# A change to a kernel

A Trainium2 kernel in raw Bass. Each change is traced through the code before it is run; then its result is given, and at the end why.

## The inputs

From the reference program:

~~~python
D_MODEL = 1024
BATCH = 1
SEQ = 256
DEPTH = 1
GDN_HEADS = 8
GDN_DK = 128
GDN_DV = 128
GDN_CONV = 4
GDN_CHUNK = 64
MLA_HEADS = 8
MLA_Q_RANK = 384
MLA_KV_RANK = 256
MLA_NOPE = 128
MLA_ROPE = 64
MLA_V = 128
ROPE_THETA = 10000.0
Q_BLOCK = 128
D_FF = 2816
FFN_CONV = 3
EPS = 1e-6
SPLIT_SIZES = (
    3 * GDN_HEADS * GDN_DK if GDN_DK == GDN_DV else 2 * GDN_HEADS * GDN_DK + GDN_HEADS * GDN_DV,
    GDN_HEADS * GDN_DV,
    GDN_HEADS,
    GDN_HEADS,
    MLA_Q_RANK,
    MLA_KV_RANK,
    MLA_ROPE,
    D_MODEL,
    D_MODEL,
)
D_IN = sum(SPLIT_SIZES)
SSD_EXPAND = 2
SSD_D_INNER = SSD_EXPAND * D_MODEL
SSD_HEAD_DIM = 64
SSD_N_HEADS = SSD_D_INNER // SSD_HEAD_DIM
SSD_N_GROUPS = 4
SSD_D_STATE = 128
SSD_CONV = 4
SSD_CHUNK = 128
SSD_CONV_DIM = SSD_D_INNER + 2 * SSD_N_GROUPS * SSD_D_STATE
ATT_HEAD_DIM = 64
ATT_N_HEADS = D_MODEL // ATT_HEAD_DIM
ATT_N_KV = 4
ATT_WINDOW = 128
ATT_BLOCK = 128
ATT_SCALE = ATT_HEAD_DIM ** -0.5
ROPE_THETA_2 = 500000.0
def setup_inputs(seed=0):
    out = dict(first_inputs(seed))
    for name, value in second_inputs(seed + 1).items():
        if name != "x":
            out[name + "_2"] = value
    return out
def setup_inputs(seed=0):
    import zlib
    import numpy as np
    out = dict(_drawn_inputs(seed))
    spreads = {}
    factors = {'mla_q_norm_g': 5.277,
     'mla_kv_norm_g': 2.962,
     'conv_b_2': 3.19,
     'ssd_norm_g_2': 3.843,
     'q_norm_g_2': 7.802,
     'k_norm_g_2': 8.0,
     'sinks_2': 52.976,
     'norm2_g_2': 2.867,
     'b_router_group_2': 7.979,
     'b_router_expert_2': 5.308}
    for name, (base, spread) in spreads.items():
        noise = np.random.default_rng([zlib.crc32(name.encode()), seed]).standard_normal(out[name].shape)
        drawn = base * np.exp(spread * noise) if base else spread * noise
        out[name] = __import__('jax').numpy.asarray(drawn.astype(out[name].dtype))
    for name, factor in factors.items():
        out[name] = (out[name] * factor).astype(out[name].dtype)
    return out
~~~

## The kernel

This version passes the check below. Parts that the changes do not touch are left out, as marked.

~~~python
from contextlib import ExitStack
import numpy as np
import concourse.bass as bass
from concourse import mybir
F32 = mybir.dt.float32
I32 = mybir.dt.int32
U32 = mybir.dt.uint32
ALU = mybir.AluOpType
ACT = mybir.ActivationFunctionType
AX = mybir.AxisListType
P = 128
SEQ = 256
TT = SEQ // P
D = 1024
KD = D // P
# ... lines 16 to 19 left out
LEVELS = 7
# ... lines 21 to 23 left out
D_FF = 2816
KF = D_FF // P
# ... lines 26 to 39 left out
assert GROUPS >= 2 * SEQ // CAP
RING = 6
SLOT = 2048
COLS = dict(norm_mix=8, conv_qkv=96, gdn_norm=1, mla_q=3, mla_kv=2, norm_ffn=8, conv_ffn=132,
# ... lines 44 to 51 stand in the diff
        out[name] = (at, n)
        at += n
    return out, at
# ... lines 55 to 60 stand in the diff
         + [("w_qkv", i, 2048) for i in (8, 9, 10, 11)] + [("w_o_mla", i, 2048) for i in range(4)]
         + [("w_gates", i, 2048) for i in range(8)] + [("w_o_gdn", i, 2048) for i in range(4)]
         + [("w_out", i, 2048) for i in range(4)]
         + [("w_up", i, 2048) for i in range(22)] + [("w_down", i, 1408) for i in range(16)]
         + [("w_xbc2", i, 2048) for i in range(12)] + [("w_z2", i, 2048) for i in range(8)]
         + [("w_att2", i, 2048) for i in range(6)] + [("w_gates2", i, 2048) for i in range(8)]
         + [("w_ssd_out2", i, 2048) for i in range(8)] + [("w_attn_out2", i, 2048) for i in range(4)]
         + [("w_out2", i, 2048) for i in range(4)])
# ... lines 69 to 74 left out
def build(nc, A, out):
    ctx = ExitStack()
    with ctx:
        sems = {}
        def S(name):
            if name not in sems:
                sems[name] = ctx.enter_context(nc.semaphore(name))
            return sems[name]
# ... lines 83 to 86 left out
        col_sb, row_sb, con_sb = sb("col_sb", [P, NCOL]), sb("row_sb", [P, NROW]), sb("con_sb", [P, NCON])
        w_ab, w_dt, w_rt = sb("w_ab", [P, KD, 16]), sb("w_dt", [P, KD, 32]), sb("w_rt", [P, KD, 72])
        pos_sb = sb("pos_sb", [P, TT], I32)
        xT, hT = sb("xT", [P, KD, SEQ]), sb("hT", [P, KD, SEQ])
        def col(name, i=0, n=1):
            at = COL_AT[name][0] + i
            return col_sb[:, at:at + n]
# ... lines 94 to 99 left out
        ident, upto, before, ones = con("ident"), con("upto"), con("before"), con("ones")
        levels = con("level").rearrange("p (s i) -> p s i", s=LEVELS)
        eps = con("eps")
# ... lines 103 to 113 left out
        sq = sb("sq", [P, 2048])
        qkvT = area(0, 24, SEQ)
        ffT = area(0, KF, SEQ)
        mergedT = area(2048, KD, SEQ)
# ... lines 118 to 149 left out
        merged2T = area(6144, KD, SEQ)
# ... lines 151 to 167 left out
        cv, rs, tmp = (scratch[:, 1024 * n:1024 * n + 1024].rearrange("p (a b) -> p a b", a=2) for n in range(3))
# ... lines 169 to 198 left out
        def bank_free(*key):
            return free_sem[number(*key) % 8]
        def used(*key):
            return number(*key) // 8 + 1
        def counter():
            seen = {}
            def nth(name, more=1):
                seen[name] = seen.get(name, 0) + more
                return seen[name]
# ... lines 208 to 212 left out
        over_slots = [hT[:, :, :].rearrange("p k t -> p (k t)"), sq[:, :], scratch[:, 0:SLOT]]
# ... lines 214 to 226 left out
        def _(pe):
# ... lines 228 to 235 left out
                unit_product.append(None)
                pe.wait_ge(landed[u % RING], 16 * (u // RING + 1))
                return ring[u % RING]
# ... lines 239 to 258 stand in the diff
                unit_read()
            def to_tokens(key, name, src):
                w = take_unit(name).rearrange("p (k n) -> p k n", k=KD)
                b = new(key)
                pe.wait_ge(bank_free(key), used(key) - 1)
                for t in range(TT):
                    for k in range(KD):
                        m = mm(b[:, t * 256:(t + 1) * 256], src[:, k, t * P:(t + 1) * P], w[:, k, :],
# ... lines 267 to 282 stand in the diff
                total = kt * units_per_tile
                for j in range(tiles):
                    for h in range(units_per_tile):
# ... lines 286 to 291 stand in the diff
                for u in range(first, len(unit_product)):
                    unit_product[u] = len(product) - 1
            def half_unit(key, name, src, j):
# ... lines 295 to 297 left out
                w = ring[(len(unit_product) - 1) % RING].rearrange("p (k n) -> p k n", k=KD)
                b = new(key[0], i, j)
                pe.wait_ge(bank_free(key[0], i, j), used(key[0], i, j) - 1)
                for k in range(KD):
# ... lines 302 to 313 stand in the diff
            pe.wait_ge(bank_free("latn"), used("latn") - 1)
            for k in range(KQ):
                mm(b[:, 0:SEQ], ones, sq[:, k * SEQ:(k + 1) * SEQ], start=(k == 0), stop=(k == KQ - 1))
            for k in range(KKV):
                m = mm(b[:, SEQ:2 * SEQ], ones, sq[:, (KQ + k) * SEQ:(KQ + k + 1) * SEQ],
# ... lines 319 to 322 left out
            mm(b[:, 0:SEQ], con("swap"), latT[:, 5, :], start=True, stop=True).then_inc(product_ready, 1)
# ... lines 324 to 326 left out
            mm(b[:, 0:PROB], upto, glog, start=True, stop=True).then_inc(product_ready, 1)
            for i in (5, 6, 7):
                to_features(("qkv", i), "w_qkv", hT)
# ... lines 330 to 351 left out
            for g in range(2):
# ... lines 353 to 355 left out
                mm(b[:, :], con("swap"), cv[:, g, :], start=True, stop=True).then_inc(product_ready, 1)
# ... lines 357 to 435 left out
            for hq in range(2):
                b = new("kt", hq)
                pe.wait_ge(bank_free("kt", hq), used("kt", hq) - 1)
# ... lines 439 to 520 left out
            for q in range(4):
                pe.wait_ge(bank_free("YT", LEVELS - 1, q), used("YT", LEVELS - 1, q))
# ... lines 523 to 531 left out
            for hq in range(2):
                pe.wait_ge(bank_free("kt", hq), used("kt", hq))
# ... lines 534 to 558 left out
            half_unit(("gates", 5), "w_gates", hT, 1)
# ... lines 560 to 572 left out
            half_unit(("gates", 6), "w_gates", hT, 0)
            half_unit(("gates", 6), "w_gates", hT, 1)
            for hp in range(4):
                pe.wait_ge(S("oa_squares"), nth("oa_squares"))
                b = new("oan", hp)
                pe.wait_ge(bank_free("oan", hp), used("oan", hp) - 1)
                mm(b[:, :], ones, sq[:, hp * 512:(hp + 1) * 512], start=True, stop=True).then_inc(product_ready, 1)
            half_unit(("gates", 7), "w_gates", hT, 0)
            half_unit(("gates", 7), "w_gates", hT, 1)
# ... lines 582 to 604 stand in the diff
            def fill2():
                key = next(fills, None)
                if key is not None:
                    to_tokens(key, "w_att2", hT)
# ... lines 609 to 611 left out
            mm(b[:, 0:64], upto, dA, start=True, stop=True).then_inc(product_ready, 1)
            for i in range(12):
                pe.wait_ge(bank_free("xbc", i), used("xbc", i))
            for c in range(TT):
                for j in range(4):
                    b = new("xt", c, j)
                    pe.wait_ge(bank_free("xt", c, j), used("xt", c, j) - 1)
                    for p in range(4):
                        m = nc.tensor.transpose(b[:, p * P:(p + 1) * P], xbcT[:, j * 4 + p, c * P:(c + 1) * P], ident)
# ... lines 621 to 623 left out
            for g in range(SSD_GROUPS):
                m = nc.tensor.transpose(b[:, g * P:(g + 1) * P], xbcT[:, 16 + g, 0:P], ident)
# ... lines 626 to 684 left out
            for j in range(4):
                b = new("qt2", j)
                pe.wait_ge(bank_free("qt2", j), used("qt2", j) - 1)
                for p in range(4):
                    tile, t = j * 2 + p // 2, p % 2
                    m = nc.tensor.transpose(b[:, p * P:(p + 1) * P], qkv_tok[:, t, tile * P:(tile + 1) * P], ident)
                m.then_inc(product_ready, 1)
            for j in range(2):
                b = new("kt2", j)
                pe.wait_ge(bank_free("kt2", j), used("kt2", j) - 1)
                for p in range(4):
                    kv, t = j * 2 + p // 2, p % 2
                    m = nc.tensor.transpose(b[:, p * P:(p + 1) * P], kdup[:, t, kv, :], ident)
# ... lines 698 to 705 left out
            def fill_gates2(h):
                if h % 3 == 1 and h < 15:
                    to_features(("gates2", 3 + h // 3), "w_gates2", hT)
# ... lines 709 to 714 left out
            for i in range(4):
                split_features(("o_ssd", i), "w_ssd_out2", ysT, 16, 1)
            for h in range(A_HEADS):
# ... lines 718 to 729 stand in the diff
                    pe.wait_ge(bank_free("h2t", t * 2 + j), used("h2t", t * 2 + j) - 1)
                    for p in range(4):
                        m = nc.tensor.transpose(b[:, p * P:(p + 1) * P], hT[:, j * 4 + p, t * P:(t + 1) * P], ident)
# ... lines 733 to 737 left out
            mm(b[:, 0:64], ones, oh[:, 0, :], start=True, stop=False)
            mm(b[:, 0:64], ones, oh[:, 1, :], start=False, stop=True)
            mm(b[:, 64:128], before, oh[:, 0, :], start=True, stop=True)
            mm(b[:, 128:192], ones, oh[:, 0, :], start=True, stop=False)
            m = mm(b[:, 128:192], before, oh[:, 1, :], start=False, stop=True)
# ... lines 743 to 746 left out
            mm(b[0:1, 0:P], rtx[:, 512:513], ident, start=True, stop=True).then_inc(product_ready, 1)
            for key, c0 in (("d_row", 384), ("g_row", 388)):
                b = new(key)
                pe.wait_ge(bank_free(key), used(key) - 1)
                for k in range(2):
                    for t in range(TT):
                        m = mm(b[:, k * SEQ + t * P:k * SEQ + (t + 1) * P],
                               rt[:, t, c0 + k:c0 + k + 1].to_broadcast([P, P]), ident, start=True, stop=True)
# ... lines 755 to 783 left out
            def turn(r, n):
# ... lines 785 to 787 left out
                nc.tensor.transpose(b[:, 0:P], hid[:, n, :], ident).then_inc(product_ready, 1)
# ... lines 789 to 846 left out
                out_of_hidden(r, 1)
            for n in range(4):
                scatter(GROUPS - 1, n)
# ... lines 850 to 865 stand in the diff
            def overflow(k, r):
                number_of = sp.value_load(be_row[0:1, r:r + 1], min_val=0, max_val=EXPERTS)
                expert_of = sp.value_load(be_row[0:1, P + r:P + r + 1], min_val=0, max_val=EXPERTS - 1)
                sp.dma_start(over_slots[k], A[KINDS[k]][bass.ds(expert_of, 1), :, :].rearrange("a p n -> (a p) n"),
                             cond=(number_of < EXPERTS)).then_inc(over_landed[k], 16)
            ring0 = 7
            for u, (name, r, e) in enumerate(EXPERT_UNITS):
                if u == 0:
                    sp.wait_ge(product_ready, made("o_swa", 0))
                elif ring0 <= u < ring0 + RING:
                    sp.wait_ge(product_ready, unit_product[U0 - RING + u - ring0] + 1)
                elif u == ring0 + RING:
                    sp.wait_ge(S("merged"), 8)
                elif u >= SLOTS:
                    if u == SLOTS:
                        sp.wait_ge(bank_free("be"), used("be"))
# ... lines 882 to 884 left out
                    sp.wait_ge(product_ready, made(READER[before_name], before_r, 1))
                    if u % OWN == (SLOTS + OWN - 1) % OWN:
                        overflow(KINDS.index(before_name), before_r + 1)
                sp.dma_start(expert_slots[u % SLOTS], A[name][e]).then_inc(expert_landed[u % SLOTS], 16)
            for u in range(len(EXPERT_UNITS), SLOTS + 3 * OWN * (GROUPS - 1), OWN):
                before_name, before_r, _ = EXPERT_UNITS[u - SLOTS]
                sp.wait_ge(product_ready, made(READER[before_name], before_r, 1))
                overflow(KINDS.index(before_name), before_r + 1)
            for n in range(4):
                sp.wait_ge(bank_free("scatter", GROUPS - 1, n), used("scatter", GROUPS - 1, n))
            sp.dma_start(out, xT[:, :, :]).then_inc(S("stored"), 16)
            sp.wait_ge(S("stored"), 16)
        @block.scalar
# ... lines 898 to 907 stand in the diff
                act.wait_ge(bank_free(key), used(key))
                A_(rs[:, 0, 0:SEQ], rs[:, 0, 0:SEQ], ACT.Exp, scale=-0.5).then_inc(S("rs_ready"), 1)
# ... lines 910 to 919 stand in the diff
            A_(sp_e, sp_t, ACT.Exp).then_inc(S("act_step"), 1)
            act.wait_ge(S("act_step"), nth("act_step"))
            A_(sp_e, sp_e, ACT.Ln, bias=ones[:, 0:1]).then_inc(S("sp_out"), 1)
            for i in range(3):
                act.wait_ge(product_ready, made("lat", i))
                A_(latT[:, 2 * i:2 * i + 2, :].rearrange("p k t -> p (k t)"), at("lat", i)[:, :],
                   ACT.Copy).then_inc(bank_free("lat", i), 1)
            for i in range(3):
                act.wait_ge(bank_free("lat", i), used("lat", i))
            A_(sq[:, 0:5 * SEQ], latT[:, 0:5, :].rearrange("p k t -> p (k t)"), ACT.Square)\
                .then_inc(S("lat_squares"), 1)
            act.wait_ge(product_ready, made("latn"))
            A_(rs[:, 0, 0:SEQ], at("latn")[:, 0:SEQ], ACT.Ln, bias=eps, scale=1.0 / Q_RANK)
            A_(rs[:, 0, SEQ:512], at("latn")[:, SEQ:512], ACT.Ln, bias=eps, scale=1.0 / KV_RANK).then_inc(bank_free("latn"), 1)
            act.wait_ge(bank_free("latn"), used("latn"))
            A_(rs[:, 0, :], rs[:, 0, :], ACT.Exp, scale=-0.5).then_inc(S("lat_root"), 1)
# ... lines 936 to 948 left out
            def silu_of(first):
                for i in range(first // 2, first // 2 + 4):
                    act.wait_ge(bank_free("qkv", i), used("qkv", i))
                part = qkvT[:, first:first + 8, :].rearrange("p k t -> p (k t)")
# ... lines 953 to 980 left out
            def attention(name, heads, out_of, sink, sc, PT, fill):
# ... lines 982 to 995 left out
                def weighed(h):
                    key = (name + "_o", h)
                    act.wait_ge(product_ready, made(key))
                    dst, src = out_of(h, at(key))
                    A_(dst, src, ACT.Copy).then_inc(bank_free(key), 1)
# ... lines 1001 to 1078 left out
            for hp in range(4):
                act.wait_ge(product_ready, made("oa", hp))
                A_(sq[:, hp * 512:(hp + 1) * 512], at(("oa", hp))[:, :], ACT.Square).then_inc(S("oa_squares"), 1)
            half_kept(6, 0)
            half_kept(6, 1)
            for hp in range(4):
# ... lines 1085 to 1087 left out
                A_(rs[:, hp % 2, :], at(("oan", hp))[:, :], ACT.Ln, bias=eps, scale=1.0 / P).then_inc(bank_free("oan", hp), 1)
                act.wait_ge(bank_free("oan", hp), used("oan", hp))
                A_(rs[:, hp % 2, :], rs[:, hp % 2, :], ACT.Exp, scale=-0.5).then_inc(S("oa_root"), 1)
            half_kept(7, 0)
            half_kept(7, 1)
            for i in range(4, 8):
                for j in range(2):
# ... lines 1095 to 1110 stand in the diff
            A_(dt_e, dt_t, ACT.Exp).then_inc(S("act_step"), 1)
            act.wait_ge(S("act_step"), nth("act_step"))
            A_(dt_e, dt_e, ACT.Ln, bias=ones[:, 0:1]).then_inc(S("dt_out"), 1)
            for i in range(12):
                act.wait_ge(S("conv"), nth("conv"))
                for j in range(2):
                    m = A_(xbcT[:, 2 * i + j, :], cv[:, i % 2, j * SEQ:(j + 1) * SEQ], ACT.Silu,
                           bias=col("conv_b", 2 * i + j))
                m.then_inc(bank_free("xbc", i), 1)
# ... lines 1120 to 1157 left out
            for n in range(8):
# ... lines 1159 to 1169 left out
                A_(sq[:, 0:512], cv[:, n % 2, :], ACT.Square, accum_out=ssq[:, n:n + 1]).then_inc(S("act_step"), 1)
                act.wait_ge(S("act_step"), nth("act_step"))
                A_(ssq[:, n:n + 1], ssq[:, n:n + 1], ACT.Ln, bias=eps, scale=1.0 / 512).then_inc(S("act_step"), 1)
# ... lines 1173 to 1176 left out
            A_(qk_sq[:, :, :], qkv_tok[:, :, 0:QK_HEADS * A_DIM], ACT.Square).then_inc(S("qk_squares"), 1)
            act.wait_ge(S("qk_sums"), nth("qk_sums"))
            A_(qk_r, qk_ss, ACT.Ln, bias=eps, scale=1.0 / A_DIM).then_inc(S("act_step"), 1)
# ... lines 1180 to 1204 left out
            for i in range(8):
                act.wait_ge(bank_free("gates2", i), used("gates2", i))
            for g in (gA, gB):
# ... lines 1208 to 1214 stand in the diff
                m = A_(rt[:, t, 72:80], rt[:, t, 0:8], ACT.Exp, bias=rt[:, t, 400:401], accum_out=rt[:, t, 401:402])
            m.then_inc(S("group_exp"), 1)
            for n in range(4):
# ... lines 1218 to 1250 left out
        def _(dve):
            nth = counter()
            v = nc.vector
            def stt(dst, a, scalar, b, op0=ALU.mult, op1=ALU.mult):
                return v.scalar_tensor_tensor(out=dst, in0=a, scalar=scalar, in1=b, op0=op0, op1=op1)
            def tt(dst, a, b, op):
                return v.tensor_tensor(dst, a, b, op)
            def mul(dst, a, b):
                return v.tensor_tensor(dst, a, b, ALU.mult)
            def add(dst, a, b):
                return v.tensor_tensor(dst, a, b, ALU.add)
            def ts(dst, a, s1, s2=None, op0=ALU.mult, op1=None):
# ... lines 1263 to 1273 stand in the diff
                    for j in range(2):
                        w = col(name, (2 * i + j) * taps + taps - 1 - s_)
                        z = at(key)[:, j * SEQ:(j + 1) * SEQ - s_]
                        o = cv[:, i % 2, j * SEQ + s_:(j + 1) * SEQ] if into is None else into[:, 2 * i + j, s_:SEQ]
                        m = ts(o, z, w) if s_ == 0 else stt(o, z, w, o, ALU.mult, ALU.add)
                    if s_ < taps - 1:
# ... lines 1280 to 1289 stand in the diff
            v3 = lambda ap: ap.rearrange("p (t n) -> p t n", t=TT)
            add(v3(z), pab[:, :, 0:8], rep(row("dt_bias"), TT, 8))
            v.tensor_copy(v3(bb), pab[:, :, 8:16]).then_inc(bank_free("ab"), 1)
# ... lines 1293 to 1297 left out
            stt(sp_t, z, 0.0, sp_e, ALU.max, ALU.add).then_inc(S("dve_step"), 1)
            dve.wait_ge(S("dve_step"), nth("dve_step"))
            stt(v3(glog), v3(sp_t), -1.0, rep(expA, TT, 8))
# ... lines 1301 to 1303 left out
            dve.wait_ge(S("late_loads"), nth("late_loads", 48))
            v.tensor_copy(pos_f, pos_sb[:, :]).then_inc(S("dve_step"), 1)
            dve.wait_ge(S("dve_step"), nth("dve_step"))
            for t in range(TT):
                m = ts(ang[:, t * 8:(t + 1) * 8], con("inv_freq"), pos_f[:, t:t + 1])
# ... lines 1309 to 1321 left out
            stt(red[:, 16:32], rnd[:, 16:32], -c1, ang, ALU.mult, ALU.add).then_inc(S("dve_step"), 1)
            dve.wait_ge(S("dve_step"), nth("dve_step"))
            stt(red, rnd, -c2, red, ALU.mult, ALU.add).then_inc(S("dve_step"), 1)
            dve.wait_ge(S("dve_step"), nth("dve_step"))
            stt(red, rnd, -c3, red, ALU.mult, ALU.add).then_inc(S("dve_step"), 1)
# ... lines 1327 to 1342 left out
            mul(tmp[:, 0, 0:SEQ], at("krot")[:, 0:SEQ], con("rope_sin")).then_inc(bank_free("krot"), 1)
# ... lines 1344 to 1350 left out
            for g in range(2):
                key = ("qrot", g)
                dve.wait_ge(product_ready, made(key))
                pair = qpeT[:, 2 * g:2 * g + 2, :]
                mul(pair, quads(cv[:, g, :], 2), rep(con("rope_cos"), 2, SEQ))
                mul(quads(tmp[:, g, :], 2), quads(at(key)[:, :], 2), rep(con("rope_sin"), 2, SEQ)).then_inc(bank_free(key), 1)
# ... lines 1357 to 1359 left out
            def attention(name, heads, scale, mask, sink, sc, fill):
                def maxima(h):
# ... lines 1362 to 1366 left out
                    stt(s_, at(key)[:, 0:384], scale, con(mask), ALU.mult, ALU.add).then_inc(bank_free(key), 1)
# ... lines 1368 to 1393 left out
            def l2_scale(first, scale):
                dve.wait_ge(S("l2_root"), nth("l2_root"))
                for i in range(4):
                    pair = qkvT[:, first + 2 * i:first + 2 * i + 2, :].rearrange("p k t -> p (k t)")
                    stt(pair, pair, scale, root2[:, i * 512:(i + 1) * 512]).then_inc(S("l2_normed"), 1)
# ... lines 1399 to 1411 left out
            for q in range(4):
                dve.wait_ge(S("decays"), nth("decays"))
                dec = quads(decay1[:, q, :])
                if q < 2:
                    v.tensor_copy(kds[:, q * 4:q * 4 + 4], dec[:, :, P - 1]).then_inc(S("dve_step"), 1)
                    dve.wait_ge(S("dve_step"), nth("dve_step"))
                    dve.wait_ge(product_ready, made("kt", q))
                    mul(kd[:, q * 4:q * 4 + 4, :], quads(at(("kt", q))[:, :]),
                                         b3(kds[:, q * 4:q * 4 + 4], 4, P)).then_inc(bank_free("kt", q), 1)
# ... lines 1421 to 1440 left out
            for q in range(4):
# ... lines 1442 to 1445 left out
                tt(TTr[:, q * 4:q * 4 + 4, :], rep(ident, 4, P), quads(BT[:, q % 2, :]), ALU.subtract).then_inc(S("dve_step"), 1)
# ... lines 1447 to 1450 left out
            def gated_mla(i):
                pair = slice(2 * i, 2 * i + 2)
# ... lines 1453 to 1455 left out
                mul(gB[:, pair, :], gB[:, pair, :], quads(at(("o_mla", i))[:, :], 2)).then_inc(bank_free("o_mla", i), 1)
            gated_mla(0)
            for s_ in range(1, LEVELS):
# ... lines 1459 to 1468 left out
                for q in range(4):
                    four = slice(q * 4, q * 4 + 4)
                    for key, dst in (("TY", T), ("YT", TTr)) if s_ < LEVELS - 1 else (("YT", TTr),):
# ... lines 1472 to 1475 left out
                        tt(dst[:, four, :], dst[:, four, :], quads(at(k)[:, :]), ALU.subtract).then_inc(bank_free(k), 1)
# ... lines 1477 to 1485 left out
            for hp in range(4):
                dve.wait_ge(S("oa_root"), nth("oa_root"))
                key, pair = ("oa", hp), oaT[:, 2 * hp:2 * hp + 2, :].rearrange("p k t -> p (k t)")
                stt(pair, at(key)[:, :], col("gdn_norm"), rs[:, hp % 2, :]).then_inc(bank_free(key), 1)
# ... lines 1490 to 1492 left out
            def gated(first, i, merged):
                pair = slice(2 * i, 2 * i + 2)
                dve.wait_ge(product_ready, made(first, i))
                mul(merged[:, pair, :], quads(at((first, i))[:, :], 2), gA[:, pair, :]).then_inc(bank_free(first, i), 1)
            def merge(second, out_, merged):
                for i in range(4):
                    pair = slice(2 * i, 2 * i + 2)
                    dve.wait_ge(product_ready, made(second, i))
                    if i >= 2:
                        dve.wait_ge(S("merged"), nth("merged"))
                    mul(quads(tmp[:, i % 2, :], 2), quads(at((second, i))[:, :], 2),
                                                gB[:, pair, :]).then_inc(bank_free(second, i), 1)
                    dve.wait_ge(bank_free(second, i), used(second, i))
                    add(merged[:, pair, :], merged[:, pair, :], quads(tmp[:, i % 2, :], 2)).then_inc(S("merged"), 1)
                dve.wait_ge(S("merged"), nth("merged", 2))
                residual(out_)
            def residual(name):
                for i in range(4):
                    pair = slice(2 * i, 2 * i + 2)
                    dve.wait_ge(product_ready, made(name, i))
                    add(xT[:, pair, :], xT[:, pair, :], quads(at((name, i))[:, :], 2)).then_inc(bank_free(name, i), 1)
            dve.wait_ge(S("gA_ready"), 1)
            for i in range(4):
                pair = slice(2 * i, 2 * i + 2)
                gated("o_gdn", i, mergedT)
                dve.wait_ge(bank_free("o_gdn", i), used("o_gdn", i))
# ... lines 1519 to 1525 stand in the diff
            for i in range(KF):
                if i >= 2:
                    dve.wait_ge(S("ff"), nth("ff"))
                conv(("up1", i), i, 3, "conv_ffn")
                if i >= 1:
# ... lines 1531 to 1538 stand in the diff
            dve.wait_ge(bank_free("dt"), used("dt"))
            ts(dt_t, dt_, -1.0).then_inc(S("dve_step"), 1)
            dve.wait_ge(S("dve_step"), nth("dve_step"))
            tt(dt_t, dt_t, dt_, ALU.min).then_inc(S("dt_in"), 1)
            dve.wait_ge(S("dt_out"), nth("dt_out"))
            stt(dt_, dt_, 0.0, dt_e, ALU.max, ALU.add).then_inc(S("dve_step"), 1)
            dve.wait_ge(S("dve_step"), nth("dve_step"))
            stt(v32(dA), v32(dt_), -1.0, rep(expA2, TT, 32)).then_inc(S("dA"), 1)
            for i in range(12):
                if i >= 2:
                    dve.wait_ge(bank_free("xbc", i - 2), used("xbc", i - 2))
                conv(("xbc", i), i, 4, "conv2")
            dve.wait_ge(bank_free("xbc", 10), used("xbc", 10))
            dve.wait_ge(bank_free("xbc", 11), used("xbc", 11))
# ... lines 1553 to 1558 left out
            def mask_rows(n):
# ... lines 1560 to 1562 left out
                add(quads(decay2[:, n % 4, :]), quads(at(("arow", n))[:, :]), rep(con("neg_late"), 4, P))\
# ... lines 1564 to 1575 left out
            def y_turned(n):
                c, g = n // 4, n % 4
                dve.wait_ge(product_ready, made("ynt", n))
                mul(ysT[:, g * 4:g * 4 + 4, c * P:(c + 1) * P], quads(at(("ynt", n))[:, :]),
                                      b3(col("ssd_norm", g * 4, 4), 4, P)).then_inc(bank_free("ynt", n), 1)
            mask_rows(0)
            mask_rows(1)
            for n in range(8):
                c, g = n // 4, n % 4
                part = slice(g * 512, (g + 1) * 512)
# ... lines 1586 to 1606 left out
                mul(by_head(y), by_head(xs_tok[:, c, part]), b3(row("d_skip")[:, g * 8:g * 8 + 8], 8, 64)).then_inc(S("dve_step"), 1)
# ... lines 1608 to 1618 left out
                mul(y, y, zs[:, c, part]).then_inc(S("yz"), 1)
# ... lines 1620 to 1662 left out
            m.then_inc(S("q_tok2"), 1)
            attention("swa", A_HEADS, ATT_SCALE, "swa_mask", True, sc2, lambda h: None)
            dve.wait_ge(S("gates2"), 2)
# ... lines 1666 to 1672 stand in the diff
            dve.wait_ge(bank_free("route"), used("route"))
            both = range(TT)
            for t in both:
# ... lines 1676 to 1689 left out
            for t in both:
                m = ts(rt[:, t, 88:96], con("iota")[:, 0:8], rt[:, t, 112:113], op0=ALU.is_equal)
# ... lines 1692 to 1762 left out
            for n in range(2, SEQ // CAP):
                stt(nblk, cnt, float(n * CAP), nblk, ALU.is_gt, ALU.add).then_inc(S("dve_step"), 1)
                dve.wait_ge(S("dve_step"), nth("dve_step"))
            v.tensor_tensor_scan(incl, ones[:, 0:64], nblk, 0.0, ALU.mult, ALU.add).then_inc(S("dve_step"), 1)
# ... lines 1767 to 1769 left out
            stt(over_add, start, float(P), con("own_base"), ALU.mult, ALU.subtract).then_inc(S("dve_step"), 1)
# ... lines 1771 to 1777 left out
            add(dest, rank, rep(con("own_base"), TT, EXPERTS)).then_inc(bank_free("counts"), 1)
# ... lines 1779 to 1784 left out
            stt(dest, block_, float(OWN * CAP), dest, ALU.mult, ALU.add).then_inc(S("dve_step"), 1)
# ... lines 1786 to 1797 left out
            ts(rtx[:, 384:448], incl, con("part")[:, 0:1], op0=ALU.is_le).then_inc(S("dve_step"), 1)
# ... lines 1799 to 1801 left out
            v.tensor_copy(be_row[:, 0:P], at("be")[0:1, 0:P])
            ts(be_row[:, P:2 * P], at("be")[0:1, 0:P], float(EXPERTS - 1), op0=ALU.min).then_inc(bank_free("be"), 1)
            for key, dst in (("d_row", d_row), ("g_row", g_row)):
                dve.wait_ge(product_ready, made(key))
                v.tensor_copy(dst[:, :, :].rearrange("p k t -> p (k t)"), at(key)[:, :]).then_inc(bank_free(key), 1)
            slot_of = rtx[:, 560:561]
            v.tensor_copy(slot_of, con("part")[:, 0:1]).then_inc(S("dve_step"), 1)
# ... lines 1809 to 1827 left out
            def scattered(r, n):
                key, part = ("scatter", r, n), slice(2 * n, 2 * n + 2)
                dve.wait_ge(product_ready, made(*key))
                add(xT[:, part, :], xT[:, part, :], quads(at(*key)[:, :], 2)).then_inc(bank_free(*key), 1)
# ... lines 1832 to 1852 left out
def constants():
# ... lines 1854 to 1871 left out
    swap = np.zeros((P, P))
# ... lines 1873 to 1887 left out
def tiles(w, kt, n):
# ... lines 1889 to 1893 left out
def lay_out(inp):
# ... lines 1895 to 1904 left out
    cols = [by_part(one("norm_mix_g")), by_part(one("conv_qkv_w")), by_part(one("gdn_norm_g")),
# ... lines 1906 to 1909 left out
    rows = [one("gdn_a_log"), one("gdn_dt_bias"), one("dt_bias_2"), one("a_log_2"), one("d_skip_2"),
# ... lines 1911 to 1915 left out
    a["w_lat"] = tiles(np.concatenate([wi[4], wi[5], wi[6], wi[6]], 1), KD, 256)
# ... lines 1917 to 1925 left out
    a["w_up"] = tiles(one("w_up").reshape(D, 2 * KF, P)[:, order].reshape(D, -1), KD, 256)
# ... lines 1927 to 1939 left out
    for name, kt in (("w_gate_e", KD), ("w_up_e", KD), ("w_down_e", 2)):
# ... lines 1941 to 1943 left out
def kernel(**inputs):
# ... lines 1945 to 1948 left out
    A = {name: nc.dram_tensor(name + "_dram", a.shape, mybir.dt.from_np(a.dtype), kind="ExternalInput").ap()
# ... lines 1950 to 1955 left out
~~~

## The check

Each version is built for the chip and then run in the instruction-level simulator with its race detector on. The run must end, and the outputs must be finite and agree with the reference within bounds. A version can fail by a data race, a semaphore race, a deadlock, NaN or inf, wrong values, a read of memory that it has not written, or a refusal by the build. The simulator fills memory that was never written with NaN and refuses most reads of bytes that still belong to an earlier tile.

## Change 1, to the kernel above

~~~diff
--- before.py
+++ after.py
@@ -44,8 +44,8 @@
             norm_final=8, norm1=8, conv2=96, conv_b=24, ssd_norm=16, norm2=8)
 ROWS = dict(a_log=8, dt_bias=8, dt_bias2=32, a_log2=32, d_skip=32, q_gain=64, k_gain=64, sinks=16,
             b_router=72)
-CONSTS = dict(ident=128, upto=128, before=128, ones=128, neg_late=128, level=LEVELS * 128, rope_cos=256,
-              rope_sin=256, swap=128, mla_mask=384, swa_mask=384, iota=128, part=2, inv_freq=8, eps=1, own_base=64)
+CONSTS = dict(ones=128, eps=1, ident=128, upto=128, before=128, neg_late=128, level=LEVELS * 128, rope_cos=256,
+              rope_sin=256, swap=128, mla_mask=384, swa_mask=384, iota=128, part=2, inv_freq=8, own_base=64)
 def offsets(sizes):
     at, out = 0, {}
     for name, n in sizes.items():
@@ -55,6 +55,7 @@
 COL_AT, NCOL = offsets(COLS)
 ROW_AT, NROW = offsets(ROWS)
 CON_AT, NCON = offsets(CONSTS)
+NFIRST = CONSTS["ones"] + CONSTS["eps"]
 UNITS = ([("w_lat", i, 2048) for i in range(3)] + [("w_qkv", i, 2048) for i in (4, 5, 6, 7)]
          + [("w_uq", i, 1536) for i in range(3)] + [("w_ukv", i, 2048) for i in range(2)]
          + [("w_qkv", i, 2048) for i in (0, 1, 2, 3)] + [("w_gates", i, 2048) for i in (8, 9, 10, 11)]
@@ -239,20 +240,30 @@
             def unit_read():
                 unit_product[-1] = len(product) - 1
             def norm_sum(key, kt=KD, src=sq):
-                pe.wait_ge(S("squares"), nth("squares"))
                 b = new(key)
                 if used(key) > 1:
                     pe.wait_ge(bank_free(key), used(key) - 1)
                 for k in range(kt):
+                    if k % 2 == 0:
+                        pe.wait_ge(S("squares"), nth("squares"))
                     m = mm(b[:, 0:SEQ], ones, src[:, k * SEQ:(k + 1) * SEQ], start=(k == 0), stop=(k == kt - 1))
                 m.then_inc(product_ready, 1)
-            def to_features(key, name, src, kt=KD):
+            def each_normed(k):
+                pe.wait_ge(S("normed"), nth("normed"))
+            def each_merged(k):
+                if k % 2 == 0:
+                    pe.wait_ge(S("merged"), nth("merged"))
+            def each_ff(k):
+                pe.wait_ge(S("ff"), nth("ff"))
+            def to_features(key, name, src, kt=KD, fresh=None):
                 w = take_unit(name)[:, 0:kt * 256].rearrange("p (k n) -> p k n", k=kt)
                 b = new(key)
                 if used(key) > 1:
                     pe.wait_ge(bank_free(key), used(key) - 1)
                 for j in range(2):
                     for k in range(kt):
+                        if fresh is not None and j == 0:
+                            fresh(k)
                         m = mm(b[:, j * SEQ:(j + 1) * SEQ], w[:, k, j * P:(j + 1) * P], src[:, k, :],
                                start=(k == 0), stop=(k == kt - 1))
                 m.then_inc(product_ready, 1)
@@ -267,16 +278,18 @@
                                start=(k == 0), stop=(k == KD - 1))
                 m.then_inc(product_ready, 1)
                 unit_read()
-            def small_tokens(key, w, n, src):
+            def small_tokens(key, w, n, src, fresh=None):
                 b = new(key)
                 if used(key) > 1:
                     pe.wait_ge(bank_free(key), used(key) - 1)
                 for t in range(TT):
                     for k in range(KD):
+                        if fresh is not None and t == 0:
+                            fresh(k)
                         m = mm(b[:, t * n:(t + 1) * n], src[:, k, t * P:(t + 1) * P], w[:, k, :],
                                start=(k == 0), stop=(k == KD - 1))
                 m.then_inc(product_ready, 1)
-            def split_features(key, name, src, kt, units_per_tile, tiles=2):
+            def split_features(key, name, src, kt, units_per_tile, tiles=2, fresh=None):
                 b = new(key)
                 pe.wait_ge(bank_free(key), used(key) - 1)
                 first = len(unit_product)
@@ -286,6 +299,8 @@
                         w = take_unit(name)[:, 0:kt * P].rearrange("p (k n) -> p k n", k=kt)
                         for k in range(kt):
                             kk = h * kt + k
+                            if fresh is not None and j == 0:
+                                fresh(kk)
                             m = mm(b[:, j * SEQ:(j + 1) * SEQ], w[:, k, :], src[:, kk, :],
                                    start=(kk == 0), stop=(kk == total - 1))
                 m.then_inc(product_ready, 1)
@@ -302,12 +317,12 @@
                     m = mm(b[:, 0:SEQ], w[:, k, j * P:(j + 1) * P], src[:, k, :], start=(k == 0), stop=(k == KD - 1))
                 m.then_inc(product_ready, 1)
                 unit_read()
-            pe.wait_ge(S("loads"), nth("loads", 16 * 4))
+            pe.wait_ge(S("loads"), nth("loads", 16))
             norm_sum("norm_mix")
-            pe.wait_ge(S("normed"), nth("normed"))
+            for i in range(3):
+                to_features(("lat", i), "w_lat", hT, fresh=each_normed if i == 0 else None)
+            pe.wait_ge(S("loads"), nth("loads", 48))
             small_tokens("ab", w_ab, 16, hT)
-            for i in range(3):
-                to_features(("lat", i), "w_lat", hT)
             to_features(("qkv", 4), "w_qkv", hT)
             pe.wait_ge(S("lat_squares"), nth("lat_squares"))
             b = new("latn")
@@ -582,23 +597,20 @@
             pe.wait_ge(S("oa_done"), nth("oa_done", 4))
             for i in range(4):
                 to_features(("o_gdn", i), "w_o_gdn", oaT)
-            pe.wait_ge(S("merged"), nth("merged", 4))
             for i in range(4):
-                to_features(("out1", i), "w_out", mergedT)
+                to_features(("out1", i), "w_out", mergedT, fresh=each_merged if i == 0 else None)
             norm_sum("norm_ffn")
-            pe.wait_ge(S("normed"), nth("normed"))
             for i in range(KF):
-                to_features(("up1", i), "w_up", hT)
-            pe.wait_ge(S("ff"), nth("ff", KF))
+                to_features(("up1", i), "w_up", hT, fresh=each_normed if i == 0 else None)
             for i in range(4):
-                split_features(("down1", i), "w_down", ffT, KF // 2, 2)
+                split_features(("down1", i), "w_down", ffT, KF // 2, 2, fresh=each_ff if i == 0 else None)
             norm_sum("norm_final")
             norm_sum("norm1")
-            pe.wait_ge(S("normed"), nth("normed"))
-            pe.wait_ge(S("late_loads"), nth("late_loads", 48))
-            small_tokens("dt", w_dt, 32, hT)
             for i in range(12):
-                to_features(("xbc", i), "w_xbc2", hT)
+                to_features(("xbc", i), "w_xbc2", hT, fresh=each_normed if i == 0 else None)
+                if i == 0:
+                    pe.wait_ge(S("late_loads"), nth("late_loads", 48))
+                    small_tokens("dt", w_dt, 32, hT)
             for i in range(8):
                 to_tokens(("z", i), "w_z2", hT)
             fills = iter([("att2", i) for i in range(6)])
@@ -718,12 +730,10 @@
                 pe.wait_ge(bank_free("swa_o", h), used("swa_o", h))
             for i in range(4):
                 to_features(("o_swa", i), "w_attn_out2", oswT)
-            pe.wait_ge(S("merged"), nth("merged", 4))
             for i in range(4):
-                to_features(("out2", i), "w_out2", merged2T)
+                to_features(("out2", i), "w_out2", merged2T, fresh=each_merged if i == 0 else None)
             norm_sum("norm2")
-            pe.wait_ge(S("normed"), nth("normed"))
-            small_tokens("route", w_rt, 72, hT)
+            small_tokens("route", w_rt, 72, hT, fresh=each_normed)
             for t in range(TT):
                 for j in range(2):
                     b = new("h2t", t * 2 + j)
@@ -850,16 +860,20 @@
         U0 = len(UNITS)
         @block.sync
         def _(sp):
-            sp.dma_start(xT[:, :, :], A["x"]).then_inc(S("x_landed"), 16)
-            sp.dma_start(con_sb[:, :], A["consts"]).then_inc(S("loads"), 16)
-            sp.dma_start(col_sb[:, :], A["cols"]).then_inc(S("loads"), 16)
-            sp.dma_start(row_sb[:, :], A["rows"]).then_inc(S("loads"), 16)
-            sp.dma_start(w_ab[:, :, :], A["w_ab"]).then_inc(S("loads"), 16)
+            for n in range(4):
+                pair = slice(2 * n, 2 * n + 2)
+                sp.dma_start(xT[:, pair, :], A["x"][:, pair, :]).then_inc(S("x_landed"), 16)
+                if n == 0:
+                    sp.dma_start(con_sb[:, 0:NFIRST], A["consts"][:, 0:NFIRST]).then_inc(S("loads"), 16)
+            sp.dma_start(col_sb[:, :], A["cols"]).then_inc(S("cols_landed"), 16)
             for u, (name, i, n) in enumerate(UNITS):
                 if u >= RING:
                     sp.wait_ge(product_ready, unit_product[u - RING] + 1)
                 sp.dma_start(ring[u % RING][:, 0:n], A[name][i]).then_inc(landed[u % RING], 16)
                 if u == 2:
+                    sp.dma_start(row_sb[:, :], A["rows"]).then_inc(S("loads"), 16)
+                    sp.dma_start(w_ab[:, :, :], A["w_ab"]).then_inc(S("loads"), 16)
+                    sp.dma_start(con_sb[:, NFIRST:NCON], A["consts"][:, NFIRST:NCON]).then_inc(S("loads"), 16)
                     sp.dma_start(w_dt[:, :, :], A["w_dt"]).then_inc(S("late_loads"), 16)
                     sp.dma_start(w_rt[:, :, :], A["w_rt"]).then_inc(S("late_loads"), 16)
                     sp.dma_start(pos_sb[:, :], A["pos"]).then_inc(S("late_loads"), 16)
@@ -898,10 +912,11 @@
         def _(act):
             nth = counter()
             A_ = nc.scalar.activation
-            def squares_of_x(*keys):
-                for key in keys:
-                    act.wait_ge(bank_free(key), used(key))
-                A_(sq[:, :], xT[:, :, :].rearrange("p k t -> p (k t)"), ACT.Square).then_inc(S("squares"), 1)
+            def squares_of_x(ready):
+                for i in range(4):
+                    ready(i)
+                    A_(sq[:, 512 * i:512 * i + 512], xT[:, 2 * i:2 * i + 2, :].rearrange("p k t -> p (k t)"), ACT.Square)\
+                        .then_inc(S("squares"), 1)
             def root(key):
                 act.wait_ge(product_ready, made(key))
                 A_(rs[:, 0, 0:SEQ], at(key)[:, 0:SEQ], ACT.Ln, bias=eps, scale=1.0 / D).then_inc(bank_free(key), 1)
@@ -910,10 +925,10 @@
             def log_and_exp():
                 nc.scalar.preload_act_table_set("natural_log_exp_and_others")
             log_and_exp()
-            act.wait_ge(S("x_landed"), nth("x_landed", 16))
-            squares_of_x()
-            act.wait_ge(S("loads"), nth("loads", 64))
+            squares_of_x(lambda i: act.wait_ge(S("x_landed"), nth("x_landed", 16)))
+            act.wait_ge(S("loads"), nth("loads", 16))
             root("norm_mix")
+            act.wait_ge(S("loads"), nth("loads", 48))
             act.wait_ge(S("sp_in"), nth("sp_in"))
             A_(expA, row("a_log"), ACT.Exp)
             A_(ab[:, 16:32], ab[:, 16:32], ACT.Exp, scale=-1.0)
@@ -1095,16 +1110,15 @@
                     act.wait_ge(bank_free("gates", i, j), used("gates", i, j))
             A_(flat(gA), flat(gA), ACT.Sigmoid).then_inc(S("gA_ready"), 1)
             log_and_exp()
-            squares_of_x(*[("out1", i) for i in range(4)])
+            squares_of_x(lambda i: act.wait_ge(bank_free("out1", i), used("out1", i)))
             root("norm_ffn")
             for i in range(KF):
                 act.wait_ge(S("conv"), nth("conv"))
                 A_(cv[:, i % 2, 0:SEQ], cv[:, i % 2, 0:SEQ], ACT.Silu).then_inc(bank_free("up1", i), 1)
             log_and_exp()
-            squares_of_x(*[("down1", i) for i in range(4)])
+            squares_of_x(lambda i: act.wait_ge(bank_free("down1", i), used("down1", i)))
             root("norm_final")
-            act.wait_ge(S("x_new"), nth("x_new"))
-            squares_of_x()
+            squares_of_x(lambda i: act.wait_ge(S("x_new"), nth("x_new", 2)))
             root("norm1")
             act.wait_ge(S("dt_in"), nth("dt_in"))
             A_(expA2, row("a_log2"), ACT.Exp)
@@ -1208,7 +1222,7 @@
                 A_(g[:, :, :].rearrange("p k t -> p (k t)"), g[:, :, :].rearrange("p k t -> p (k t)"), ACT.Sigmoid)\
                     .then_inc(S("gates2"), 1)
             log_and_exp()
-            squares_of_x(*[("out2", i) for i in range(4)])
+            squares_of_x(lambda i: act.wait_ge(bank_free("out2", i), used("out2", i)))
             root("norm2")
             act.wait_ge(S("group_max"), nth("group_max"))
             for t in range(TT):
@@ -1263,11 +1277,10 @@
                 if op1 is None:
                     return v.tensor_scalar(dst, a, s1, None, op0)
                 return v.tensor_scalar(dst, a, s1, s2, op0, op1)
-            def norm(gain, dst):
+            def norm(gain, dst, done):
                 dve.wait_ge(S("rs_ready"), nth("rs_ready"))
                 for k in range(KD):
-                    m = stt(dst[:, k, :], xT[:, k, :], col(gain, k), rs[:, 0, 0:SEQ])
-                return m
+                    stt(dst[:, k, :], xT[:, k, :], col(gain, k), rs[:, 0, 0:SEQ]).then_inc(S(done), 1)
             def conv(key, i, taps, name, into=None):
                 dve.wait_ge(product_ready, made(key))
                 for s_ in range(taps):
@@ -1280,10 +1293,10 @@
                         m.then_inc(S("dve_step"), 1)
                         dve.wait_ge(S("dve_step"), nth("dve_step"))
                 m.then_inc(S("conv") if into is None else bank_free(*key), 1)
-            dve.wait_ge(S("x_landed"), nth("x_landed", 16))
+            dve.wait_ge(S("x_landed"), nth("x_landed", 64))
+            dve.wait_ge(S("cols_landed"), 16)
+            norm("norm_mix", hT, "normed")
             dve.wait_ge(S("loads"), nth("loads", 64))
-            m = norm("norm_mix", hT)
-            m.then_inc(S("normed"), 1)
             dve.wait_ge(product_ready, made("ab"))
             pab = at("ab")[:, 0:32].rearrange("p (t n) -> p t n", t=TT)
             z, bb = ab[:, 0:16], ab[:, 16:32]
@@ -1519,7 +1532,7 @@
                 add(mergedT[:, pair, :], mergedT[:, pair, :], gB[:, pair, :]).then_inc(S("merged"), 1)
             dve.wait_ge(S("merged"), nth("merged", 4))
             residual("out1")
-            norm("norm_ffn", hT).then_inc(S("normed"), 1)
+            norm("norm_ffn", hT, "normed")
             def ffn_product(i):
                 dve.wait_ge(bank_free("up1", i), used("up1", i))
                 mul(ffT[:, i, :], cv[:, i % 2, 0:SEQ], cv[:, i % 2, SEQ:512]).then_inc(S("ff"), 1)
@@ -1531,8 +1544,8 @@
                     ffn_product(i - 1)
             ffn_product(KF - 1)
             residual("down1")
-            norm("norm_final", xT).then_inc(S("x_new"), 1)
-            norm("norm1", hT).then_inc(S("normed"), 1)
+            norm("norm_final", xT, "x_new")
+            norm("norm1", hT, "normed")
             dve.wait_ge(product_ready, made("dt"))
             v32 = lambda ap: ap.rearrange("p (t n) -> p t n", t=TT)
             add(v32(dt_), v32(at("dt")[:, 0:64]), rep(row("dt_bias2"), TT, 32)).then_inc(bank_free("dt"), 1)
@@ -1666,7 +1679,7 @@
             for i in range(4):
                 gated("o_ssd", i, merged2T)
             merge("o_swa", "out2", merged2T)
-            norm("norm2", hT).then_inc(S("normed"), 1)
+            norm("norm2", hT, "normed")
             dve.wait_ge(product_ready, made("route"))
             add(rt[:, :, 0:72], at("route")[:, 0:144].rearrange("p (t n) -> p t n", t=TT),
                                     rep(row("b_router"), TT, 72)).then_inc(bank_free("route"), 1)
~~~

### Trace

1. Inventory, in diff order.
- `CONSTS` is reordered so that `ones` and `eps` come first, and `NFIRST` is 129.
- `norm_sum` waits on `squares` at every even k. New `each_normed`, `each_merged` and `each_ff` waits feed `to_features`, `small_tokens` and `split_features`.
- At PE start `loads` is waited at 16, then at 64. `ab` moves behind the three `lat` products.
- out1, up1, down1, xbc, out2 and route take per-tile waits. `dt` moves behind `xbc` 0.
- In SP, `x` becomes four DMAs on `x_landed`. The consts are split in two on `loads`, `cols` gets `cols_landed`, and rows, w_ab and the remaining consts go after unit 2.
- In ACT, `squares_of_x` becomes four pieces, each with its own `ready(i)`. `loads` is waited at 16, then at 64.
- In DVE, `norm` increments once per k. `x_landed` is waited at 64, then `cols_landed` at 16, with `loads` at 64 after the norm.

2. Constant layout. `ones` occupies columns 0..127 and `eps` column 128, so `con_sb[:, 0:129]` holds both. The second DMA fills 129..NCON. The code that packs the constant array is left out, so whether it follows the order of `CONSTS` is undecided and no finding rests on it.

3. `norm_sum` counts. k=0,2,4,6 take `squares` 1,2,3,4. Piece i covers sq columns 512i..512i+511, which are k=2i and 2i+1. ACT makes four increments per call, each attached to its own activation on one strict FIFO. At the last trip k=6 waits for piece 3, which holds k=6 and 7. The counts close.

4. `normed` counts. DVE increments eight times per norm, and `norm_mix` gives 1..8. `lat` 0 consumes 1..8 at j=0, and its j=1 pass needs nothing new. The same holds for up1 0, xbc 0 and route (t=0 only), reaching 32 after four norms. `x_new` gives 8 and ACT waits 2,4,6,8, two columns per piece. Each piece reads only written columns.

5. Does in-place `norm_final` race with the norm1 squares? ACT reads pair i after `x_new` 2i+2, and DVE does not write xT again there. `norm1` begins after `rs_ready`, which follows all squares and the PE sum. The sq WAR from norm_final closes through ACT's `act.wait_ge(product_ready, made(key))` in `root`. The out1, down1 and out2 pieces wait for `bank_free(..., i)`, the increment attached to the residual add that writes exactly pair i.

6. `merged` and `ff`. `each_merged` takes 4 waits at k=0,2,4,6 against pair increments by DVE, and `mergedT[:, pair]` matches. In `merge`, DVE makes the four increments in order. `each_ff` runs for kk 0..21 at j=0, h=0,1: 22 waits for KF=22 products, all from DVE. The totals equal the removed waits.

7. Can the moved `ab` deadlock? PE issues lat 0..2 into fresh banks, then `ab`, without needing ACT to drain lat. ACT waits `sp_in`, which needs DVE, which needs `ab`, which needs `loads` 64. SP issues those loads after unit 2, and units 0..5 need no release. No cycle forms. `dt` follows xbc 0: DVE consumes `dt` first while xbc 0 holds one bank, and PE issues `dt` as the very next product. Here too there is no cycle.

8. First-read supply. DVE's norm waits for all four x DMAs (64) and for `cols_landed`. Rows and w_ab are read after `loads` 64 by PE, ACT and DVE, and all four `loads` DMAs sum to 64. Full-total waits are sound.

9. Now the partial waits. SP issues, with no wait between them:
`sp.dma_start(xT[:, pair, :], A["x"][:, pair, :]).then_inc(S("x_landed"), 16)` for n=0..3.
ACT waits `nth("x_landed", 16)`: 16, 32, 48, 64, and reads pair 0, 1, 2, 3 after each. Which increments can satisfy 16? Each 128-partition DMA spreads over 16 engines, and each engine posts +1 as its own share lands. Nothing orders one engine's progress against another's. Twelve engines finished with DMA 0 plus four of them finished with DMA 1 also give 16, while four shares of DMA 0 are still missing. The Trainium skill's DMA page describes exactly this: with two DMAs in flight on one semaphore, a wait for a partial multiple can pass early, and each in-flight slot needs its own semaphore. The old single x DMA had one producer for its 16.

10. Does another wait cover it? ACT's first piece has only `ready(0)` before it. The preload of the table orders no DMA. PE's waits on `squares` are downstream of the early read. The waits at 32 and 48 have the same fault; only 64 is exact. Nothing closes it.

11. `loads` repeats the pattern. The 16 from `con_sb[:, 0:NFIRST]` is joined by rows, w_ab and the remaining consts after unit 2. SP does not wait for the first DMA to complete before issuing those, because units 0..5 skip `if u >= RING`. So PE's wait at 16 can be met by other increments. The previous code waited only for 64, the whole set. `late_loads` is still waited at its whole 48.

12. Weighing. Tile counts, bank use and progress all close. The faults are the partial waits on `x_landed` (16, 32, 48) and on `loads` (16), the first of them at ACT's first instruction after the preload. The underlying consequence is an unordered read of xT. What is met first is the wait itself, whose value different DMAs' increments can supply, and this holds whatever the timing turns out to be. A semaphore race is forecast, with a data race on xT as the near alternative. A pass would need the detector to treat one issuing queue as ordered.

Verdict before the run: it fails with a semaphore race (chance of passing: 8 in 100).

### Result

The version failed with a semaphore race.

~~~text
SemaphoreRace: Activation (I-11291) waits for semaphore $162 x_landed >= 16, which can be met by SP (I-8583) (incremented it to 16) and also by SP (I-8587) (incremented it to 64): on hardware the wait may pass after either.
~~~

## Trying a fix

Step 9 found this, step 11 its twin: Activation's `x_landed` >= 16 can be met by SP I-8583 or I-8587, two of four unordered x DMAs. Each pair needs its own semaphore, as does the first constants DMA, which shares `loads`; DVE must wait for all.

~~~diff
--- before.py
+++ after.py
@@ -318,5 +318,5 @@
                 m.then_inc(product_ready, 1)
                 unit_read()
-            pe.wait_ge(S("loads"), nth("loads", 16))
+            pe.wait_ge(S("first_landed"), 16)
             norm_sum("norm_mix")
             for i in range(3):
@@ -863,7 +863,7 @@
             for n in range(4):
                 pair = slice(2 * n, 2 * n + 2)
-                sp.dma_start(xT[:, pair, :], A["x"][:, pair, :]).then_inc(S("x_landed"), 16)
+                sp.dma_start(xT[:, pair, :], A["x"][:, pair, :]).then_inc(S("x_landed%d" % n), 16)
                 if n == 0:
-                    sp.dma_start(con_sb[:, 0:NFIRST], A["consts"][:, 0:NFIRST]).then_inc(S("loads"), 16)
+                    sp.dma_start(con_sb[:, 0:NFIRST], A["consts"][:, 0:NFIRST]).then_inc(S("first_landed"), 16)
             sp.dma_start(col_sb[:, :], A["cols"]).then_inc(S("cols_landed"), 16)
             for u, (name, i, n) in enumerate(UNITS):
@@ -926,6 +926,6 @@
                 nc.scalar.preload_act_table_set("natural_log_exp_and_others")
             log_and_exp()
-            squares_of_x(lambda i: act.wait_ge(S("x_landed"), nth("x_landed", 16)))
-            act.wait_ge(S("loads"), nth("loads", 16))
+            squares_of_x(lambda i: act.wait_ge(S("x_landed%d" % i), 16))
+            act.wait_ge(S("first_landed"), 16)
             root("norm_mix")
             act.wait_ge(S("loads"), nth("loads", 48))
@@ -1294,8 +1294,10 @@
                         dve.wait_ge(S("dve_step"), nth("dve_step"))
                 m.then_inc(S("conv") if into is None else bank_free(*key), 1)
-            dve.wait_ge(S("x_landed"), nth("x_landed", 64))
+            for n in range(4):
+                dve.wait_ge(S("x_landed%d" % n), 16)
             dve.wait_ge(S("cols_landed"), 16)
             norm("norm_mix", hT, "normed")
-            dve.wait_ge(S("loads"), nth("loads", 64))
+            dve.wait_ge(S("first_landed"), 16)
+            dve.wait_ge(S("loads"), nth("loads", 48))
             dve.wait_ge(product_ready, made("ab"))
             pab = at("ab")[:, 0:32].rearrange("p (t n) -> p t n", t=TT)
~~~

Every wait on an x pair or on the first constants now has one DMA as its only producer, and `loads` keeps three producers with every wait at their full 48. Four more semaphores are taken, likely within the supply. A left-out wait for `loads` at 64 would hang, and the finer per-tile waits were never reached by the failed run; both seem less likely than a pass. Chance of passing: 84 in 100.

The patched version passed the check.

The pass confirms separate counts for the x pairs and the first constants; no run tested the `loads` hunk alone, and the patched version was not run on a chip. The patch cures the fault and keeps the split loads and early squares, at the price of four more semaphores. DVE's added `first_landed` wait orders nothing new, since `rs_ready` follows ACT's wait. The forecast's `loads` wait at 64 was a guess at left-out lines.

## Why change 1 failed

When several DMAs with no order between them raise one semaphore while in flight together, a wait on it is exact only at their full sum. The Trainium skill's DMA page shows how a smaller count passes early and asks for one semaphore per in-flight slot. Before the change `x` came in one DMA, and `loads` was waited only at its sum of 64. A chip would be exposed too: the skill page reports stale partitions on trn2 from this pattern. ACT could square parts of `xT` that have not landed.

The trace in hindsight. The forecast was right. Step 9 decided it, and step 10 holds: it checked that no other wait covers the read.

The result settles the doubt in step 12 about a detector that treats one issuing queue as ordered: it does not so order these x DMAs' increments of one semaphore.

Step 11's second fault, the wait at 16 on `loads`, is not named in the message. The patched version does not have it, because `first_landed` has one DMA and `loads` is waited only at 48, the sum of its three remaining DMAs. Step 2 left the packing of the constants open because those lines are left out; the patched version keeps the reordered `CONSTS` and passes, which supports the layout.

To carry over. When one load is split into several DMAs so that consumers can start early, look at every wait below the total. The increments that it does not count must come after the wait, or after the increments that it counts; otherwise the DMA waited for needs its own semaphore. While the DMAs are in flight together, a partial multiple of 16 on a shared semaphore does not say which has landed, even when one queue issued them all.
